# A change to a kernel

A Trainium2 kernel in Tile. Each change is traced through the code before it is run; then its result is given, and at the end why.

## The inputs

From the reference program:

~~~python
D_MODEL = 1024
BATCH = 1
SEQ = 1024
DEPTH = 1
CHUNK = 64
N_MEM = 256
NORM_EPS = 1e-6
RW_HEAD = 64
RW_HEADS = D_MODEL // RW_HEAD
RW_WIDTH = RW_HEADS * RW_HEAD
RW_DECAY_RANK = 64
RW_ICLR_RANK = 64
RW_GATE_RANK = 160
RW_LN_EPS = 64e-5
RW_COLS = 3 * RW_WIDTH + RW_DECAY_RANK + RW_ICLR_RANK + RW_GATE_RANK
RW_SPLITS = (RW_WIDTH, 2 * RW_WIDTH, 3 * RW_WIDTH,
             3 * RW_WIDTH + RW_DECAY_RANK,
             3 * RW_WIDTH + RW_DECAY_RANK + RW_ICLR_RANK)
HG_KEY = 128
HG_HEADS = D_MODEL // HG_KEY
HG_VAL = D_MODEL // HG_HEADS
HG_WIDTH = HG_HEADS * HG_KEY
HG_VWIDTH = HG_HEADS * HG_VAL
HG_COLS = 2 * HG_WIDTH + 2 * HG_VWIDTH
HG_SPLITS = (HG_WIDTH, 2 * HG_WIDTH, 2 * HG_WIDTH + HG_VWIDTH)
GATE_COLS = 2 * D_MODEL
IN_COLS = RW_COLS + HG_COLS + GATE_COLS
XA_HEADS = 4
XA_HEAD = D_MODEL // XA_HEADS
D_FF = ((8 * D_MODEL + 3 * 256 - 1) // (3 * 256)) * 256
kernel_name = 'rwkv7_hgrn2_griffin_merge_block'
_drawn_inputs = setup_inputs
def setup_inputs(seed: int = 0) -> dict:
    key = jax.random.key(seed)
    ks = iter(jax.random.split(key, 32))
    L, D = DEPTH, D_MODEL
    def nrm(shape, scale):
        return scale * jax.random.normal(next(ks), shape, jnp.float32)
    def gain(shape):
        return 1.0 + nrm(shape, 0.02)
    return {
        'x': nrm((BATCH, SEQ, D), 1.0),
        'mem': nrm((BATCH, N_MEM, D), 1.0),
        'norm_mix_g': gain((L, D)),
        'w_in': nrm((L, D, IN_COLS), D ** -0.5),
        'rw_mu': jax.random.uniform(next(ks), (L, RW_COLS), jnp.float32),
        'rw_w0': -1.0 + nrm((L, RW_WIDTH), 0.5),
        'rw_w2': nrm((L, RW_DECAY_RANK, RW_WIDTH), 0.5 * RW_DECAY_RANK ** -0.5),
        'rw_a0': nrm((L, RW_WIDTH), 0.1),
        'rw_a2': nrm((L, RW_ICLR_RANK, RW_WIDTH), 0.5 * RW_ICLR_RANK ** -0.5),
        'rw_g2': nrm((L, RW_GATE_RANK, RW_WIDTH), RW_GATE_RANK ** -0.5),
        'rw_k_k': 0.85 + nrm((L, RW_WIDTH), 0.02),
        'rw_k_a': gain((L, RW_WIDTH)),
        'rw_r_k': nrm((L, RW_HEADS, RW_HEAD), 0.1),
        'rw_ln_w': gain((L, RW_WIDTH)),
        'rw_ln_b': nrm((L, RW_WIDTH), 0.02),
        'hg_lb_logits': nrm((L + 1, HG_WIDTH), 0.5),
        'hg_norm_g': gain((L, HG_VAL)),
        'w_out': nrm((L, D, D), D ** -0.5),
        'norm_xa_g': gain((L, D)),
        'norm_mem_g': gain((L, D)),
        'xa_wq': nrm((L, D, D), D ** -0.5),
        'xa_wk': nrm((L, D, D), D ** -0.5),
        'xa_wv': nrm((L, D, D), D ** -0.5),
        'xa_wo': nrm((L, D, D), D ** -0.5),
        'norm_ffn_g': gain((L, D)),
        'ffn_w1': nrm((L, D, D_FF), D ** -0.5),
        'ffn_w3': nrm((L, D, D_FF), D ** -0.5),
        'ffn_w2': nrm((L, D_FF, D), D_FF ** -0.5),
        'norm_final_g': gain((D,)),
    }
def setup_inputs(seed=0):
    import zlib
    import numpy as np
    out = dict(_drawn_inputs(seed))
    spreads = {}
    factors = {'norm_mix_g': 3.561,
     'rw_w2': 2.93,
     'rw_a0': 3.72,
     'rw_k_k': 64.0,
     'rw_k_a': 8.0,
     'rw_ln_w': 64.0,
     'rw_ln_b': 64.0,
     'hg_lb_logits': 2.853,
     'hg_norm_g': 21.666,
     'norm_xa_g': 8.0,
     'norm_mem_g': 8.0,
     'norm_ffn_g': 22.387,
     'norm_final_g': 7.475}
    for name, (base, spread) in spreads.items():
        noise = np.random.default_rng([zlib.crc32(name.encode()), seed]).standard_normal(out[name].shape)
        drawn = base * np.exp(spread * noise) if base else spread * noise
        out[name] = __import__('jax').numpy.asarray(drawn.astype(out[name].dtype))
    for name, factor in factors.items():
        out[name] = (out[name] * factor).astype(out[name].dtype)
    return out
~~~

## The kernel

This version passes the check below. Parts that the changes do not touch are left out, as marked.

~~~python
import math
from contextlib import ExitStack
import concourse.bass as bass
import concourse.tile as tile
from concourse import mybir
from concourse.masks import make_identity
from concourse._compat import with_exitstack
F32 = mybir.dt.float32
F32R = mybir.dt.float32r
AF = mybir.ActivationFunctionType
ALU = mybir.AluOpType
AX = mybir.AxisListType
PSUM = bass.MemoryType.PSUM
DRAM = bass.MemoryType.DRAM
P = 128
D = 1024
S = 1024
KT = D // P
HALF = 512
NHALF = S // HALF
EPS = 1e-6
RW_LN_EPS = 64e-5
# ... lines 23 to 25 left out
HGC = 4096
@with_exitstack
def tile_trunk(ctx, tc, x, mem, norm_mix_g, w_in, rw_mu, rw_w0, rw_w2, rw_a0, rw_a2, rw_g2,
# ... lines 29 to 34 left out
    const = ctx.enter_context(tc.tile_pool(name="const", bufs=1))
# ... lines 36 to 41 left out
    nhalf = const.tile([P, 8], F32, name="nhalf")
# ... lines 43 to 54 left out
        at = 0
# ... lines 56 to 100 left out
    def rstd(dst, ss, tmp, n, inv, eps):
        nc.vector.tensor_scalar(tmp, ss, inv, eps, op0=ALU.mult, op1=ALU.add)
        nc.gpsimd.tensor_tensor(dst, tmp, nhalf[:, 0:n], op=ALU.pow)
    def split(hi, lo, src, hi_eng="act", lo_eng="pool"):
        if hi_eng == "act":
            nc.scalar.activation(hi, src, AF.Copy)
        else:
            nc.vector.tensor_copy(hi, src)
        e = nc.gpsimd if lo_eng == "pool" else nc.vector
        e.tensor_tensor(lo, src, hi.bitcast(F32), op=ALU.subtract)
    def load_split(pool, src, k0, n, hi, lo, step, bufs, alt=False, **eng):
# ... lines 112 to 114 left out
            raw = pool.tile([P, step, n], F32, tag="wraw", name="wraw", bufs=bufs)
# ... lines 116 to 123 left out
    def normalize(src, pool, junk=None):
# ... lines 125 to 127 left out
            junk = pool.tile([P, D], mybir.dt.bfloat16, tag="junk", name="junk", bufs=1)
# ... lines 129 to 133 left out
    def transpose_split(src, g, hi, lo, tsl, psp, tag="tr", k0=0, kn=KT):
# ... lines 135 to 158 left out
    vd_ = scratch("v_d", [S, D])
# ... lines 160 to 173 left out
    wpool = mix.enter_context(tpool(name="w_in", bufs=2))
    def load_w(col, n=P):
        hi = wpool.tile([P, KT, P], F32R, tag="whi", name="whi")
        lo = wpool.tile([P, KT, P], F32R, tag="wlo", name="wlo")
# ... lines 178 to 180 left out
    C = 128
    rst = const.tile([P, HALF], mybir.dt.bfloat16, name="rst128")
# ... lines 183 to 195 left out
        same = {}
# ... lines 197 to 213 left out
        nc.vector.tensor_tensor(diff, same[4], same[32], op=ALU.subtract)
# ... lines 215 to 226 left out
    def rw_prep(rctx):
        cp = rctx.enter_context(tpool(name="rp_c", bufs=1))
        fp = rctx.enter_context(tpool(name="rp_f", bufs=2))
# ... lines 230 to 283 left out
        def factors(j, h, tiles):
# ... lines 285 to 287 left out
            T = lambda name: fp.tile([P, HALF], F32, tag="tmp", name=name, bufs=9)
# ... lines 289 to 311 left out
            BK = fp.tile([P, 8, 2, 64], F32, tag="BK", name="BK")
# ... lines 313 to 352 left out
        with tpool(name="a0", bufs=2) as a0:
            flat = lambda t: t.rearrange("p c t -> p (c t)")
            bk = [flat(fp.tile([P, 8, P], F32, tag="BK", name="tok")) for _ in range(2)]
# ... lines 356 to 360 left out
            junk = vz[1][:, 0:HALF].bitcast(mybir.dt.bfloat16)
# ... lines 362 to 383 left out
            ms = [flat(fp.tile([P, 8, P], F32, tag="BK", name="tok")) for _ in range(NMT)]
# ... lines 385 to 406 left out
        for t, n in ((0, 128), (1, 32)):
# ... lines 408 to 411 left out
                w = tuple(wpool.tile([P, KT, P], F32R, tag=tg, name=tg) for tg in ("whi", "wlo"))
# ... lines 413 to 417 left out
            for h in range(NHALF):
# ... lines 419 to 422 left out
                if t == 0:
                    split(sh[:, hs], sl_[:, hs], xg)
                else:
                    nc.scalar.activation(sh[0:m, hs], xg[0:m, :], AF.Copy)
                    nc.vector.tensor_tensor(sh[32:64, hs], xg[32:64, :], sh[32:64, hs].bitcast(F32), op=ALU.subtract)
            sg.append((sh, sl_))
        next(pending.pop(0), None)
        for c in range(2):
            cs = slice(c * HALF, (c + 1) * HALF)
            raw = fp.tile([P, HALF], F32, tag="k", name="g2r", bufs=4)
            nc.sync.dma_start(out=raw, in_=rw_g2[0, 0:128, cs])
            gh = fp.tile([P, HALF], F32R, tag="g2h", name="g2h", bufs=1)
            gl = fp.tile([P, HALF], F32R, tag="g2l", name="g2l", bufs=1)
            split(gh, gl, raw)
            raw = fp.tile([P, HALF], F32, tag="k", name="g2r", bufs=4)
            for a in range(3):
                nc.sync.dma_start(out=raw[32 * a:32 * a + 32, :], in_=rw_g2[0, 128:160, cs])
            g3 = fp.tile([P, HALF], F32R, tag="g2s", name="g2s", bufs=1)
            nc.scalar.activation(g3[0:96, :], raw[0:96, :], AF.Copy)
            nc.vector.tensor_tensor(g3[64:96, :], raw[64:96, :], g3[64:96, :].bitcast(F32), op=ALU.subtract)
            for jj in range(4):
                fs = slice(jj * P, (jj + 1) * P)
                for h in range(NHALF):
# ... lines 446 to 450 left out
                    nc.scalar.activation(gt, ps, AF.Copy)
# ... lines 452 to 454 left out
    def mixing(mctx):
        cp = mctx.enter_context(tpool(name="mx_c", bufs=1))
        fp = mctx.enter_context(tpool(name="rc_f", bufs=1))
        jp = mctx.enter_context(tpool(name="rc_j", bufs=2))
# ... lines 459 to 464 left out
        H = [slice(64 * hh, 64 * hh + 64) for hh in range(2)]
        sc = gp.tile([P, 4, C], F32, name="sc")
        nc.gpsimd.memset(sc, 0.0)
        ARs = [cp.tile([P, 8, 4, 64], F32, name=f"AR{i}") for i in range(2)]
        for t in ARs:
            for hh in range(2):
                nc.gpsimd.memset(t[H[1 - hh], :, 1 + hh, :], 0.0)
        U = cp.tile([P, 8, 64], F32, name="U")
# ... lines 473 to 486 stand in the diff
            if r is None:
# ... lines 488 to 498 stand in the diff
                    return False
                locks.add(lock)
                return True
            return f
        NJ = 2 * (S // P)
# ... lines 504 to 527 stand in the diff
                    nc.sync.dma_start(out=AR[H[hh], c::2, 2 * hh:2 * hh + 2, :].rearrange("p j a t -> p j (a t)"),
                                      in_=ard[j0:j0 + 4, h, H[hh], c0 + c, :].rearrange("j p t -> p j t"))
            BK = fp.tile([P, 8, P], F32, tag="BK", name="BK")
            nc.sync.dma_start(out=BK.rearrange("p (j c) t -> p j (c t)", c=2),
# ... lines 532 to 538 stand in the diff
                pscs = [pw.tile([P, 4, 2, 64], F32, tag="w", name=f"psc{hh}") for hh in range(2)]
                for e in range(c4.start, c4.stop):
                    for hh in range(2):
                        nc.tensor.matmul(pscs[hh][:, e - c4.start, :, :].rearrange("p a t -> p (a t)"), BK[H[hh], e, :],
                                         AR[H[hh], e, 2 * hh:2 * hh + 2, :].rearrange("p a t -> p (a t)"),
                                         start=True, stop=True)
                for hh in range(2):
                    hs, ks_, psc = H[hh], H[1 - hh], pscs[hh]
# ... lines 547 to 572 stand in the diff
            Af = Aq.rearrange("p s t -> p (s t)")
            nc.vector.tensor_tensor(x, A2[:, :, 1, :], Af[:, 1:1024:66].unsqueeze(2).to_broadcast([P, 16, 32]),
                                    op=ALU.mult)
# ... lines 576 to 582 stand in the diff
                    pr = fp.tile([P, 8, 2, 32], F32, tag="pr", name="pr")
                    nc.vector.tensor_tensor(
# ... lines 585 to 597 stand in the diff
                    y1, y2 = slice(64 * hh, 64 * hh + 32), slice(64 * hh + 32, 64 * hh + 64)
                    nc.tensor.matmul(py[y2, e, :], BS[y1, e, 32:64], TT[y1, e, :], start=True, stop=True,
                                     tile_position=(y1.start, y2.start))
            flags.add(("py", n))
            Y = fp.tile([P, 8, 32], F32, tag="pr", name="Y")
            for hh in range(2):
                y2 = slice(64 * hh + 32, 64 * hh + 64)
                nc.scalar.activation(Y[y2], py[y2], AF.Copy)
            for d in (1, 0):
# ... lines 607 to 613 stand in the diff
                for hh in range(2):
                    y1, y2 = slice(64 * hh, 64 * hh + 32), slice(64 * hh + 32, 64 * hh + 64)
                    nc.tensor.matmul(pu[y1, e, :], Y[y2, e, :], U[y2, e, 32:64], start=True, stop=True,
                                     tile_position=(y2.start, y1.start))
            for hh in range(2):
                y1 = slice(64 * hh, 64 * hh + 32)
# ... lines 620 to 628 stand in the diff
                        for hh in range(2):
                            nc.vector.memset(Z[H[hh], 0::2, hh, :], 0.0)
                last = i == 7 and c == 1
                eL = eLall[:, j0:j0 + 4, h, c0 + c:c0 + c + 1].to_broadcast([P, 4, 64])
                for jj in range(4):
                    for hh in range(2):
                        nc.tensor.matmul(pr[H[hh], jj, :], AR[:, 2 * jj + c, 3 * hh, :], Z[:, 2 * jj + c, hh, :],
                                         start=True, stop=True)
                R = fp.tile([P, 4, 64], F32, tag="R", name="R")
                nc.scalar.activation(R, pr, AF.Copy)
                for jj in range(4):
                    for hh in range(2):
                        nc.tensor.matmul(po[H[c], jj, hh, :], AR[:, 2 * jj + c, 1 + hh, :],
                                         Z[:, 2 * jj + c, hh, :], start=jj + hh == 0, stop=False)
                if not last:
                    Se = fp.tile([P, 4, 64], F32, tag="Se", name="Se")
# ... lines 645 to 658 stand in the diff
                            nc.tensor.matmul(pS[H[hh], jj, :], BKTs[n][:, 2 * jj + c, H[hh]], Z[:, 2 * jj + c, hh, :],
                                             start=True, stop=True)
                for jj in range(4):
                    for hh in range(2):
                        nc.tensor.matmul(po[H[c], jj, hh, :], SR[:, 2 * jj + c, hh, :], Z[:, 2 * jj + c, hh, :],
                                         start=False, stop=jj + hh == 4)
                if not last:
                    Sx = fp.tile([P, 4, 64], F32, tag="Sx", name="Sx")
                    nc.vector.tensor_tensor(Sx, pS, eL, op=ALU.mult)
                    to = Z[:, 1::2, :, :] if c == 0 else states[n + 1][:, 0::2, :, :]
# ... lines 669 to 674 stand in the diff
            b8 = lambda n: st[:, n, :].unsqueeze(2).to_broadcast([P, 8, 64])
            nc.vector.tensor_reduce(st[:, 0, :].unsqueeze(2), o8, axis=AX.X, op=ALU.add)
# ... lines 677 to 700 stand in the diff
                for j in range(j0, j0 + 4):
                    ready(j, h, "a")
        parts = {}
        def ready(j, h, what):
# ... lines 705 to 731 stand in the diff
        TD = lambda name: gp.tile([P, HALF], F32, tag="td", name=name, bufs=3)
        B2 = lambda name: gp.tile([P, HALF], F32, tag=name, name=name, bufs=2)
        M_ = lambda name: gp.tile([P, HALF], F32, tag="m", name=name, bufs=4)
        act = nc.scalar.activation
        NU = KT
        HEAD = 48
        hstate = {}
        cs = [slice(c * C, (c + 1) * C) for c in range(4)]
        X = [{} for _ in range(NU)]
# ... lines 741 to 780 stand in the diff
                pt = pw.tile([P, 4, P], F32, tag="w", name="piv")
                for i in range(4):
# ... lines 783 to 847 stand in the diff
            khT = gp.tile([P, 4, C], F32, tag="khT", name="khT")
            act(khT, pkh, AF.Copy)
            psA = pw.tile([P, 4, C], F32, tag="w", name="psA")
            for c in range(4):
                nc.tensor.matmul(psA[:, c, :], kb[:, cs[c]], qb[:, cs[c]], start=True, stop=True)
            for hh in (64, 32):
                for c in range(4):
                    for o in range(0, C, 2 * hh):
                        a = c * C + o
                        nc.tensor.matmul(psA[o:o + hh, c, o + hh:o + 2 * hh], M[hh][:, a:a + hh],
# ... lines 858 to 873 stand in the diff
            for c in range(nS):
                nc.tensor.matmul(pS[:, c, :], khT[:, c, :], iv[:, 4 * h + c, :], start=True, stop=True)
            S0 = [None if h == 0 else hstate["S"]]
            for c in range(nS):
                Sn = gp.tile([P, C], F32, tag="S", name="Sh", bufs=5)
                if S0[-1] is None:
                    nc.vector.tensor_copy(Sn, pS[:, c, :])
                else:
# ... lines 882 to 888 stand in the diff
                if S0[c] is not None:
# ... lines 890 to 970 stand in the diff
    h1d = dram.tile([S, D], F32, name="h1_d")
    h2d = dram.tile([S, D], F32, name="h2_d")
    FF = ffn_w1.shape[2]
    FT = FF // P
    act1 = ctx.enter_context(tpool(name="act1", bufs=1))
    def act(pool):
        return tuple(pool.tile([P, KT, HALF], F32R, tag=n, name=n) for n in ("ah", "al"))
    def attention_block(xctx):
# ... lines 979 to 989 left out
        W = 256
        def load_w(src, col, lo_eng=None):
            s3 = src[0, :, col:col + W].rearrange("(k p) c -> p k c", p=P)
            w = []
            for k in range(0, KT, 2):
                raw = rp.tile([P, 2, W], F32, tag="wraw", name="wraw")
                nc.sync.dma_start(out=raw, in_=s3[:, k:k + 2, :])
                hi, lo = (wp.tile([P, 2, W], F32R, tag=n, name=n) for n in ("whi", "wlo"))
                split(hi, lo, raw, lo_eng=lo_eng or ("pool", "dve")[k // 2 % 2])
                w += [(hi[:, n, :], lo[:, n, :]) for n in range(2)]
            return w
        Kh = kp.tile([P, KT, NM], F32R, name="Kh")
        Kl = kp.tile([P, KT, NM], F32R, name="Kl")
        Vh = vp.tile([P, NMT, D], F32R, name="Vh")
        Vl = vp.tile([P, NMT, D], F32R, name="Vl")
# ... lines 1005 to 1010 left out
        mT = [[mT[e][k // 4][:, k % 4, :] for k in range(KT)] for e in range(2)]
        for c in range(D // W):
            w = w0 if c == 0 else load_w(xa_wk, c * W)
            for t in range(2):
                ps = pp.tile([P, HALF], F32, tag="proj", name="pk")
                for k in range(KT):
                    mm3(ps[:, 0:NM], w[k][0][:, t * P:(t + 1) * P], w[k][1][:, t * P:(t + 1) * P],
                        mT[0][k], mT[1][k], k == 0, k == KT - 1)
# ... lines 1019 to 1049 left out
        for h in range(NHALF):
            a = act((act0, act1)[h])
            for k in range(KT):
                raw = hp.tile([P, HALF], F32, tag="h", name="yraw")
# ... lines 1054 to 1067 left out
        def weights(h, hd):
            w = load_w(xa_wq, hd * HD)
            qh = hp.tile([P, 2, HALF], F32R, tag="h", name="qh")
            ql = hp.tile([P, 2, HALF], F32R, tag="h", name="ql")
            for t in range(2):
                ps = pp.tile([P, HALF], F32, tag="proj", name="pq")
                for k in range(KT):
                    mm3(ps, w[k][0][:, t * P:(t + 1) * P], w[k][1][:, t * P:(t + 1) * P],
                        xaT[h][0][:, k, :], xaT[h][1][:, k, :], k == 0, k == KT - 1)
                nc.scalar.activation(qh[:, t, :], ps, AF.Copy)
                nc.vector.tensor_tensor(ql[:, t, :], ps, qh[:, t, :].bitcast(F32), op=ALU.subtract)
                yield
            p = hp.tile([P, 4, NM], F32, tag="h", name="p")
            st = sp.tile([P, 3, 4], F32, tag="sm", name="sm")
            for i2 in range(2):
                ps = px.tile([P, 2, NM], F32, tag="x", name="psc")
                for n in range(2):
                    ts_ = slice((2 * i2 + n) * P, (2 * i2 + n + 1) * P)
                    for t in range(2):
                        mm3(ps[:, n, :], qh[:, t, ts_], ql[:, t, ts_], Kh[:, 2 * hd + t, :], Kl[:, 2 * hd + t, :],
                            t == 0, t == 1)
                mx = st[:, 0, 2 * i2:2 * i2 + 2]
                nc.vector.tensor_reduce(mx.unsqueeze(2), ps, axis=AX.X, op=ALU.max)
                nc.vector.tensor_scalar(mx, mx, -1.0 / 16, None, op0=ALU.mult)
                for n in range(2):
                    i = 2 * i2 + n
                    nc.scalar.activation(p[:, i, :], ps[:, n, :], AF.Exp, scale=1.0 / 16, bias=st[:, 0, i:i + 1],
                                         accum_out=st[:, 1, i:i + 1])
            nc.vector.reciprocal(st[:, 2, :], st[:, 1, :])
            for i in range(4):
                nc.vector.tensor_scalar(p[:, i, :], p[:, i, :], st[:, 2, i:i + 1], None, op0=ALU.mult)
            yield p
# ... lines 1100 to 1145 left out
    fp = ctx.enter_context(tpool(name="f_f", bufs=1))
# ... lines 1147 to 1152 left out
    def load_w13(src, col):
        hi = wp.tile([P, KT, P], F32R, tag="whi", name="whi")
        lo = wp.tile([P, KT, P], F32R, tag="wlo", name="wlo")
# ... lines 1156 to 1167 left out
    ILAST = 3
    for h in range(NHALF):
# ... lines 1170 to 1188 left out
        for c in range(2):
            cs = slice(c * HALF, (c + 1) * HALF)
            acc = [pw.tile([P, HALF], F32, tag=f"acc{i}", name=f"acc{i}") for i in range(4)]
            w2 = {}
            for f in range(FT):
                raw = wp.tile([P, HALF], F32, tag="wraw", name="w2raw")
# ... lines 1195 to 1197 left out
                if f < FT - ILAST:
                    steps = [(i, f) for i in range(4)]
                elif f == FT - 1:
                    steps = [(i, g) for i in range(4) for g in range(FT - ILAST, FT)]
                else:
                    steps = []
# ... lines 1204 to 1216 left out
            for i in range(4):
# ... lines 1218 to 1220 left out
                junk = sp.tile([P, HALF], mybir.dt.bfloat16, tag="junkf", name="junkf", bufs=1)
# ... lines 1222 to 1251 left out
~~~

## The check

Each version is built for the chip and then run in the instruction-level simulator with its race detector on. The run must end, and the outputs must be finite and agree with the reference within bounds. A version can fail by a data race, a semaphore race, a deadlock, NaN or inf, wrong values, a read of memory that it has not written, or a refusal by the build. The simulator fills memory that was never written with NaN and refuses most reads of bytes that still belong to an earlier tile. Tile gives a tile its slot at its first write; tiles of one tag take their slots in the order in which the code first writes them, while other ready work may be reordered; a deadlock over slots is found when the kernel is built. The race detector takes semaphore waits and drains, with what follows from them, as order. Queue order serves between TensorE's matmuls and transposes, except in the row-tile case below; on another engine it does not order a compute instruction's write after an earlier compute instruction's read, whatever the distance. It also counts as data races, when nothing orders them, two engines on one PSUM bank and 32-partition quadrant, reads included; two matmuls from different row tiles of one tiling mode into one bank and quadrant; and two Pool instructions in which different Q7 cores both read or both write the same 16 partitions, the cores being counted from each operand's start partition. A wait on an engine's compute instruction covers its earlier compute instructions. Most reads of SBUF or PSUM bytes last written under another tensor's name are refused, padding included.

## Change 1, to the kernel above

~~~diff
--- before.py
+++ after.py
@@ -473,14 +473,15 @@
         for hh in range(2):
             nc.gpsimd.memset(U[64 * hh + 32:64 * hh + 64, :, 0:32], 0.0)
         cm = pc.tile([P, 2, 4, 64], F32, name="cm")
-        now, at = -12, 0
+        slot, at, clock = -12, 0, 0.0
+        SLOT = 1.37
         procs = []
         locks, flags = set(), set()
-        def pe(slot=0, after=1, cond=None):
-            return True, slot, after, cond
-        def on(slot=0, after=1, cond=None):
-            return False, slot, after, cond
-        def start(gen, prio=0):
+        def pe(took, after=1.6, first=-99, cond=None):
+            return took, after, first, cond
+        def on(after=1.3, first=-99, cond=None):
+            return 0, after, first, cond
+        def start(gen, prio=0.0):
             resume([prio, len(procs), gen, None])
         def resume(p):
             r = next(p[2], None)
@@ -488,11 +489,11 @@
                 if p in procs:
                     procs.remove(p)
                 return
-            p[3] = (r[0], max(r[1], now + r[2]), r[3])
+            p[3] = (r[0], clock + r[0] * 0 + r[1], r[2], r[3])
             if p not in procs:
                 procs.append(p)
         def due(p):
-            return p[3][1] <= now and (p[3][2] is None or p[3][2]())
+            return p[3][1] <= clock and p[3][2] <= slot and (p[3][3] is None or p[3][3]())
         def free(lock):
             def f():
                 if lock in locks:
@@ -504,24 +505,21 @@
         PERIOD = 21
         steps = [0] * (NJ + 2)
         states, BKTs = {}, {}
-        loaded = set()
         lnws = {}
         def bkt(n, o, BK):
             BKT = BKTs[n] = jp.tile([P, 8, P], F32, tag="BKT", name="BKT")
             for q in range(2):
-                yield pe(o + 8 + 4 * q)
+                yield pe(0.5, 1.0, o + 8 + 4 * q)
                 pbk = pw.tile([P, 4, P], F32, tag="w", name="pbk")
                 for e in range(4):
                     nc.tensor.transpose(pbk[:, e, :], BK[:, 4 * q + e, :], ident)
                 nc.scalar.activation(BKT[:, 4 * q:4 * q + 4, :], pbk, AF.Copy)
-            loaded.remove(n)
+            locks.remove("BK")
         def job(n):
             o = PERIOD * n
             j0, h, i, c0 = 4 * (n // 8), n % 8 // 4, n % 8, 2 * (n % 4)
-            if n >= 2:
-                yield on(o - 8, 0, lambda: steps[n - 2] >= 4)
-            yield on(0, 0, lambda: not loaded)
-            loaded.add(n)
+            yield on(0, o - 8, lambda: n < 2 or steps[n - 2] >= 4)
+            yield on(0, -99, free("BK"))
             AR = ARs[n % 2]
             for hh in range(2):
                 for c in range(2):
@@ -532,7 +530,8 @@
                               in_=bkd[j0:j0 + 4, h, :, c0:c0 + 2, :].rearrange("j p c t -> p j (c t)"))
             m = lambda rows, e: keep[rows, e, :].unsqueeze(1).to_broadcast([rows.stop - rows.start, 4, 64])
             for b, c4 in enumerate((slice(0, 4), slice(4, 8))):
-                yield pe(o + 1 + 3 * b, 2, lambda: (n < 2 or steps[n - 2] >= 6) and (n < 1 or ("py", n - 1) in flags))
+                yield pe(1.3, 3.5, o + 1 + 3 * b,
+                         lambda: (n < 2 or steps[n - 2] >= 6) and (n < 1 or ("py", n - 1) in flags))
                 if b == 0:
                     SR = jp.tile([P, 8, 2, 64], F32, tag="SR", name="SR")
                     BS = fp.tile([P, 8, 64], F32, tag="BS", name="BS")
@@ -547,26 +546,22 @@
                     nc.vector.tensor_tensor(BS[hs, c4, :], psc[hs, :, hh, :], m(hs, 0), op=ALU.mult)
                     nc.vector.tensor_tensor(AR[ks_, c4, 3 * hh, :], psc[ks_, :, hh, :], m(ks_, 0), op=ALU.mult)
                     nc.vector.tensor_tensor(SR[:, c4, hh, :], psc[:, :, 1 - hh, :], m(slice(0, P), 1), op=ALU.mult)
+            yield on(2.5)
             Ad = dram.tile([32, 32, 32], F32, tag="Ad", name="Ad", bufs=2)
             for d in range(2):
                 for hh in range(2):
                     r0 = 64 * hh + 32 * d
                     nc.sync.dma_start(out=Ad[2 * hh + d::4, :, :].rearrange("c s t -> s c t"),
                                       in_=BS[r0:r0 + 32, :, 32 * d:32 * d + 32])
-            yield on(0, 2)
+            start(bkt(n, o, BK), 0.5)
+            yield on(3.0)
             Aq = fp.tile([P, 32, 32], F32, tag="Aq", name="Aq")
             nc.sync.dma_start(out=Aq.rearrange("p s t -> p (s t)"),
                               in_=Ad.rearrange("b s t -> b (s t)").unsqueeze(0).to_broadcast([4, 32, 1024]))
             Tq = fp.tile([P, 8, 32], F32, tag="Tq", name="Tq")
             nc.sync.dma_start(out=Tq.rearrange("p c t -> p (c t)"),
                               in_=eye_d.unsqueeze(1).to_broadcast([4, 32, 256]))
-            start(bkt(n, o, BK), 0)
-            Z = states[n] = jp.tile([P, 8, 2, 64], F32, tag="Z", name="Z")
-            v5 = vd_[i * P:(i + 1) * P, j0 * P:(j0 + 4) * P].rearrange("(c p) (j q f) -> p j c q f", p=64, q=2, f=64)
-            for hh in range(2):
-                for c in range(2):
-                    nc.sync.dma_start(out=Z[H[1 - hh], c::2, hh, :], in_=v5[:, :, c, hh, :])
-            yield on(o + 9, 0, lambda: n < 1 or ("pu", n - 1) in flags)
+            yield on(3.0, -99, lambda: n < 1 or ("pu", n - 1) in flags)
             pr = fp.tile([P, 8, 2, 32], F32, tag="pr", name="pr")
             A2 = Aq.rearrange("p (m r) t -> p m r t", r=2)
             x = pr.rearrange("p c r s -> p (c r s)").rearrange("p (m t) -> p m t", t=32)
@@ -576,7 +571,7 @@
             nc.vector.tensor_tensor(A2[:, :, 0, :], A2[:, :, 0, :], x, op=ALU.add)
             nc.gpsimd.memset(Af[:, 0:1024:33], 1.0)
             for k, ms in enumerate(((15, 14, 13), (12, 11), (10, 9), (8, 7), (6,), (5,), (4,), (3,), (2,), (1,), (0,))):
-                yield on(o + 10 + k)
+                yield on(1.6)
                 for mm in ms:
                     s, i0 = 2 * mm, mm // 2
                     ni, nt = 8 - i0, 32 - s
@@ -585,13 +580,21 @@
                         pr[:, 0:ni, :, 0:nt], Tq[:, i0:, s:].unsqueeze(2).to_broadcast([P, ni, 2, nt]),
                         Aq[:, s:s + 2, s:].unsqueeze(1).to_broadcast([P, ni, 2, nt]), op=ALU.mult)
                     nc.vector.tensor_reduce(Tq[:, i0:, s:s + 2].unsqueeze(3), pr[:, 0:ni, :, 0:nt], axis=AX.X, op=ALU.add)
+                if k == 5:
+                    Z = states[n] = jp.tile([P, 8, 2, 64], F32, tag="Z", name="Z")
+                    v5 = vd_[i * P:(i + 1) * P, j0 * P:(j0 + 4) * P].rearrange("(c p) (j q f) -> p j c q f", p=64, q=2,
+                                                                              f=64)
+                    for hh in range(2):
+                        for c in range(2):
+                            nc.sync.dma_start(out=Z[H[1 - hh], c::2, hh, :], in_=v5[:, :, c, hh, :])
+            yield on(0.9)
             Td = dram.tile([P, 8, 32], F32, tag="Td", name="Td", bufs=2)
             nc.sync.dma_start(out=Td.rearrange("(q i g) e t -> g e q i t", q=4, g=4).rearrange("g e q i t -> (g e) (q i) t"),
                               in_=Tq.rearrange("p i t -> p (i t)"))
-            yield on()
+            yield on(2.6)
             TT = fp.tile([P, 8, 32], F32, tag="TT", name="TT")
             nc.sync.dma_start(out=TT, in_=Td)
-            yield pe(0, 3, lambda: n == 0 or steps[n - 1] >= 5)
+            yield pe(0.8, 3.4, -99, lambda: n == 0 or steps[n - 1] >= 5)
             py = pw.tile([P, 8, 32], F32, tag="w", name="py")
             for e in range(8):
                 for hh in range(2):
@@ -607,7 +610,7 @@
                 for hh in range(2):
                     r0 = 64 * hh + 32 * d
                     nc.vector.transpose(U[r0:r0 + 32, :, 32 * d:32 * d + 32], TT[r0:r0 + 32, :, :])
-            yield pe(o + 26, 2)
+            yield pe(0.8, 2.8)
             flags.add(("pu", n))
             pu = pw.tile([P, 8, 32], F32, tag="w", name="pu")
             for e in range(8):
@@ -620,9 +623,8 @@
                 nc.scalar.activation(U[y1, :, 32:64], pu[y1], AF.Copy)
             po = None
             pr, pa, pS = cm[:, 0, :, :], cm[:, 1, :, :], cm[:, 0, :, :]
-            o += 24
             for c in range(2):
-                yield pe(o + 11 * c, 2, lambda: n == 0 or steps[n - 1] >= 7)
+                yield pe(1.6, 0 if c == 0 else 3.2, o + (25, 35)[c], lambda: n == 0 or steps[n - 1] >= 7)
                 if c == 0:
                     po = po_.tile([P, 4, 2, 64], F32, tag="o", name="po")
                     if i == 0:
@@ -645,14 +647,14 @@
                     for hh in range(2):
                         nc.gpsimd.tensor_tensor(Se[H[hh]], Z[H[hh], c::2, hh, :], eL[H[hh]], op=ALU.mult)
                 steps[n] += 1
-                yield pe(o + 11 * c + 4 - c, 2)
+                yield pe(0.8, 2.4, o + (28, 38)[c])
                 for jj in range(4):
                     for hh in range(2):
                         nc.tensor.matmul(pa[H[hh], jj, :], U[H[hh], 2 * jj + c, :], R[H[hh], jj, :], start=True, stop=True)
                 for hh in range(2):
                     nc.scalar.activation(Z[H[hh], c::2, hh, :], pa[H[hh]], AF.Copy)
                 steps[n] += 1
-                yield pe(o + 11 * c + 7 - c, 2)
+                yield pe(1.5, 2.8, o + (31, 41)[c], lambda: c == 0 or last or n + 1 in states)
                 if not last:
                     for jj in range(4):
                         for hh in range(2):
@@ -669,6 +671,7 @@
                     for hh in range(2):
                         nc.vector.tensor_tensor(to[H[hh], :, hh, :], Sx[H[hh]], Se[H[hh]], op=ALU.add)
                 steps[n] += 1
+            yield on(1.0)
             st = fp.tile([P, 4, 8], F32, tag="st", name="st", bufs=2)
             xc = fp.tile([P, 8, 64], F32, tag="xc", name="xc")
             o8 = po.rearrange("p i h v -> p (i h) v")
@@ -677,24 +680,29 @@
             nc.vector.tensor_scalar(st[:, 0, :], st[:, 0, :], 1.0 / 64, None, op0=ALU.mult)
             nc.vector.tensor_tensor(xc, o8, b8(0), op=ALU.subtract)
             steps[n] += 1
-            yield on(0, 0, free("zb"))
+            yield on(0, -99, free("zb"))
             if i == 0:
                 lnws[0] = fp.tile([P, HALF], F32, tag="lnw", name="lnw")
                 nc.sync.dma_start(out=lnws[0], in_=rw_ln_w[0, j0 * P:(j0 + 4) * P].partition_broadcast(P))
             lnw = lnws[0]
             zb = fp.tile([P, HALF], F32, tag="zb", name="zb")
             nc.sync.dma_start(out=zb, in_=zd[i * P:(i + 1) * P, j0 * P:(j0 + 4) * P])
-            for e in range(8):
-                junk = fp.tile([P, 64], mybir.dt.bfloat16, tag="junk", name="junk")
-                nc.scalar.activation(junk, xc[:, e, :], AF.Square, accum_out=st[:, 1, e:e + 1])
-            yield on(0, 2)
-            rstd(st[:, 3, :], st[:, 1, :], st[:, 2, :], 8, 1.0 / 64, RW_LN_EPS)
+            for q in range(2):
+                yield on(1.7)
+                for e in range(4 * q, 4 * q + 4):
+                    junk = fp.tile([P, 64], mybir.dt.bfloat16, tag="junk", name="junk")
+                    nc.scalar.activation(junk, xc[:, e, :], AF.Square, accum_out=st[:, 1, e:e + 1])
+            yield on(2.0)
+            nc.vector.tensor_scalar(st[:, 2, :], st[:, 1, :], 1.0 / 64, RW_LN_EPS, op0=ALU.mult, op1=ALU.add)
+            yield on(0.4)
+            nc.gpsimd.tensor_tensor(st[:, 3, :], st[:, 2, :], nhalf[:, 0:8], op=ALU.pow)
             nc.gpsimd.tensor_tensor(xc, xc, b8(3), op=ALU.mult)
-            yield on(0, 2)
+            yield on(2.0)
             xf = xc.rearrange("p e v -> p (e v)")
             nc.gpsimd.tensor_tensor(xf, xf, lnw, op=ALU.mult)
+            yield on(1.4)
             nc.gpsimd.tensor_tensor(xf, xf, zb, op=ALU.add)
-            yield on()
+            yield on(1.8)
             nc.sync.dma_start(out=yad[i * P:(i + 1) * P, j0 * P:(j0 + 4) * P], in_=xf)
             locks.remove("zb")
             if i % 4 == 3:
@@ -705,27 +713,28 @@
             d = parts.setdefault((j, h), set())
             d.add(what)
             if len(d) == 3:
-                start(merge(j, h), 4)
+                start(merge(j, h), 6.0)
         def spill(j, h, what, t):
             nc.sync.dma_start(out=(sad if what == "s" else sbd)[j, h], in_=t)
             ready(j, h, what)
         def merge(j, h):
-            yield on(0, 3, free("merge"))
-            yield on(0, 0, free("zb"))
+            yield on(4.0, -99, free("merge"))
+            yield on(0, -99, free("zb"))
             ya = fp.tile([P, 4, P], F32, tag="zb", name="mya")
             y = fp.tile([P, HALF], F32, tag="msa", name="msa")
             yb = fp.tile([P, HALF], F32, tag="msb", name="msb")
             nc.sync.dma_start(out=ya, in_=tok3(yad, h, j * P, P))
             nc.sync.dma_start(out=y, in_=sad[j, h])
             nc.sync.dma_start(out=yb, in_=sbd[j, h])
-            yield pe(0, 3)
+            yield pe(0.5, 5.0)
             pt = pw.tile([P, 4, P], F32, tag="w", name="pya")
             for i in range(4):
                 nc.tensor.transpose(pt[:, i, :], ya[:, i, :], ident)
             nc.vector.tensor_tensor(y, pt.rearrange("p i t -> p (i t)"), y, op=ALU.mult)
-            nc.gpsimd.tensor_tensor(y, y, yb, op=ALU.add)
             locks.remove("zb")
             yield on()
+            nc.gpsimd.tensor_tensor(y, y, yb, op=ALU.add)
+            yield on(1.8)
             nc.sync.dma_start(out=yd[j, h], in_=y)
             locks.remove("merge")
         T = lambda name: gp.tile([P, HALF], F32, tag="t", name=name, bufs=2)
@@ -741,40 +750,49 @@
         def ev_k(j, h, ps):
             k, b = X[j]["k", h], X[j]["b", h] = B2("k"), B2("b")
             act(k, ps, AF.Sigmoid)
+            yield on()
             nc.vector.tensor_scalar(k, k, vd(OM_LB, j), vd(LB, j), op0=ALU.mult, op1=ALU.add)
             nc.vector.tensor_scalar(b, k, 1e-18, None, op0=ALU.max)
+            flags.add(("k", j, h))
         def ev_q(j, h, ps):
             t = TD("sgq")
             q = X[j]["q", h] = B2("q")
             act(t, ps, AF.Sigmoid)
+            yield on()
             nc.vector.tensor_tensor(q, ps, t, op=ALU.mult)
+            flags.add(("q", j, h))
         def ev_s(j, h, ps):
             t = TD("sgs")
             s = X[j]["sb", h] = B2("sb")
             act(t, ps, AF.Sigmoid)
+            yield on()
             nc.vector.tensor_tensor(s, ps, t, op=ALU.mult)
         def ev_g(j, h, ps):
             t, s = TD("sgg"), X[j]["sb", h]
             act(t, ps, AF.Sigmoid)
+            yield on()
             nc.gpsimd.tensor_tensor(s, s, t, op=ALU.mult)
+            flags.add(("sb", j, h))
         def ev(name):
             def f(j, h, ps):
                 t = X[j][name, h] = TD(name)
                 act(t, ps, AF.Copy)
+                yield on()
+                flags.add((name, j, h))
             return f
         def logs(j):
-            yield on(HEAD * j + 16, 0, lambda: ("ev_q", j, 1) in flags)
+            yield on(0, HEAD * j + 16, lambda: all((n, j, h) in flags for n in "kq" for h in range(NHALF)))
             for h in range(NHALF):
-                k, b = X[j]["k", h], X[j]["b", h]
-                act(b, b, AF.Ln)
-                nc.gpsimd.tensor_scalar(k, k, -1.0, 1.0, op0=ALU.mult, op1=ALU.add)
-            nc.vector.tensor_tensor_scan(X[j]["b", 0], rst, X[j]["b", 0], 0.0, op0=ALU.mult, op1=ALU.add)
-            yield on()
-            nc.vector.tensor_tensor_scan(X[j]["b", 1], rst, X[j]["b", 1], 0.0, op0=ALU.mult, op1=ALU.add)
-            flags.add(("logs", j))
+                act(X[j]["b", h], X[j]["b", h], AF.Ln)
+                nc.gpsimd.tensor_scalar(X[j]["k", h], X[j]["k", h], -1.0, 1.0, op0=ALU.mult, op1=ALU.add)
+            for h in range(NHALF):
+                yield on(2.6 if h == 0 else 1.3)
+                nc.vector.tensor_tensor_scan(X[j]["b", h], rst, X[j]["b", h], 0.0, op0=ALU.mult, op1=ALU.add)
+                flags.add(("b", j, h))
         def ivt(j):
             for h in range(NHALF):
-                yield pe(HEAD * j + 21 + 4 * h, 0, lambda: ("it", h) in X[j] and hstate.get("done", 0) >= NHALF * j)
+                yield pe(0.5, 0, HEAD * j + 21 + 4 * h,
+                         lambda: ("it", j, h) in flags and hstate.get("done", 0) >= NHALF * j)
                 if h == 0:
                     iv = X[j]["iv"] = gp.tile([P, 8, P], F32, tag="iv", name="iv")
                 it = X[j]["it", h]
@@ -783,65 +801,70 @@
                     nc.tensor.transpose(pt[:, i, :], it[:, i * P:(i + 1) * P], ident)
                 act(iv[:, 4 * h:4 * h + 4, :], pt, AF.Copy)
         def gate_a(j):
-            yield on(HEAD * j + 51, 0, lambda: ("sa", 1) in X[j])
+            yield on(0, HEAD * j + 50, lambda: ("sa", j, 1) in flags)
             g = TD("g")
             nc.sync.dma_start(out=g, in_=gd[j, 0])
-            yield on()
+            yield on(2.6)
             for h in range(NHALF):
                 act(X[j]["sa", h], X[j]["sa", h], AF.Sigmoid)
             for h in range(NHALF):
-                yield on(0, 1)
+                yield on(1.6)
                 t = X[j]["sa", h]
                 nc.gpsimd.tensor_tensor(t, t, g, op=ALU.mult)
-                yield on()
+                yield on(1.6)
                 spill(j, h, "s", t)
                 if h == 0:
-                    yield on(0, 2)
+                    yield on(2.6)
                     g = TD("g")
                     nc.sync.dma_start(out=g, in_=gd[j, 1])
-                    yield on()
+                    yield on(1.6)
+            flags.add(("gate", j))
         def hgrn(j, h):
             s0 = HEAD * j + (18 if h == 0 else 30 if j == NU - 1 else 40)
-            yield on(s0, 0, lambda: hstate.get("done", 0) == NHALF * j + h and ("logs", j) in flags)
+            yield on(1.3, s0, lambda: hstate.get("done", 0) == NHALF * j + h and ("b", j, h) in flags)
             b, k, q = (X[j][n, h] for n in "bkq")
             eb = T("eb")
             act(eb, b, AF.Exp)
+            kh = T("kh")
+            for c in range(4):
+                act(kh[:, cs[c]], b[:, cs[c]], AF.Exp, scale=-1.0, bias=b[:, c * C + C - 1:c * C + C])
+            yield on()
             el = gp.tile([P, 4], F32, tag="el", name="el", bufs=2)
             nc.gpsimd.tensor_copy(el, eb[:, C - 1::C])
             qe = gp.tile([P, HALF], F32, tag="qe", name="qe")
             nc.gpsimd.tensor_tensor(qe, q, eb, op=ALU.mult)
-            kh = T("kh")
-            for c in range(4):
-                act(kh[:, cs[c]], b[:, cs[c]], AF.Exp, scale=-1.0, bias=b[:, c * C + C - 1:c * C + C])
-            nc.vector.tensor_tensor(kh, kh, k, op=ALU.mult)
-            yield on()
             b4 = b.rearrange("p (n t) -> p n t", t=4)
             d = T("d")
             nc.vector.tensor_tensor(d.rearrange("p (n t) -> p n t", t=4), b4,
                                     b4[:, :, 1:2].to_broadcast([P, HALF // 4, 4]), op=ALU.subtract)
+            yield on()
             qb, kb = M_("qb"), M_("kb")
             act(qb, d, AF.Exp)
             act(kb, d, AF.Exp, scale=-1.0)
-            nc.vector.tensor_tensor(qb, qb, q, op=ALU.mult)
-            nc.gpsimd.tensor_tensor(kb, kb, k, op=ALU.mult)
+            nc.vector.tensor_tensor(kh, kh, k, op=ALU.mult)
             def level(n, hh):
                 blk = lambda ap: ap.rearrange("p (n t) -> p n t", t=2 * hh)
                 nb = HALF // (2 * hh)
-                m = M_(f"m{hh}")
+                m = M[hh] = M_(f"m{hh}")
                 b3, m3, k3, q3 = blk(b), blk(m), blk(k), blk(q)
                 ref = b3[:, :, hh - 1:hh].to_broadcast([P, nb, hh])
                 e1, e2 = (nc.vector, nc.gpsimd) if n % 2 else (nc.gpsimd, nc.vector)
                 e1.tensor_tensor(m3[:, :, 0:hh], ref, b3[:, :, 0:hh], op=ALU.subtract)
                 e2.tensor_tensor(m3[:, :, hh:], b3[:, :, hh:], ref, op=ALU.subtract)
+                yield on()
                 act(m, m, AF.Exp)
+                yield on()
                 e1.tensor_tensor(m3[:, :, 0:hh], m3[:, :, 0:hh], k3[:, :, 0:hh], op=ALU.mult)
                 e2.tensor_tensor(m3[:, :, hh:], m3[:, :, hh:], q3[:, :, hh:], op=ALU.mult)
-                return m
+                flags.add(("m", j, h, hh))
             M = {}
+            yield on(1.9)
+            nc.vector.tensor_tensor(qb, qb, q, op=ALU.mult)
+            nc.gpsimd.tensor_tensor(kb, kb, k, op=ALU.mult)
             for n, hh in enumerate((64, 32)):
-                yield on()
-                M[hh] = level(n, hh)
-            yield pe(0, 2)
+                start(level(n, hh), 2.0)
+                yield on(1.6)
+            yield pe(2.5, 2.0, -99, lambda: ("m", j, h, 32) in flags)
             pkh = pw.tile([P, 4, C], F32, tag="w", name="pkh")
             for c in range(4):
                 nc.tensor.transpose(pkh[:, c, :], kh[:, cs[c]], ident)
@@ -858,16 +881,17 @@
                                          M[hh][:, a + hh:a + 2 * hh], start=True, stop=True)
             nc.vector.copy_predicated(sc, mk[0].unsqueeze(1).to_broadcast([P, 4, C]), psA)
             for n, hh in enumerate((16, 8, 4)):
-                yield on()
-                M[hh] = level(n, hh)
-            flags.add(("free", j, h))
+                yield on(1.6)
+                start(level(n, hh), 2.0)
             for hh in (16, 8, 4):
-                yield pe()
+                yield pe(0.95, 1.6, -99, lambda: ("m", j, h, hh) in flags)
+                if hh == 4:
+                    flags.add(("free", j, h))
                 psl = pw.tile([P, 4, C], F32, tag="w", name="psl")
                 for c in range(4):
                     nc.tensor.matmul(psl[:, c, :], M[hh][:, cs[c]], M[hh][:, cs[c]], start=True, stop=True)
                 nc.vector.copy_predicated(sc, mk[hh].unsqueeze(1).to_broadcast([P, 4, C]), psl)
-            yield pe()
+            yield pe(0.95)
             iv = X[j]["iv"]
             pS = pw.tile([P, 4, C], F32, tag="w", name="pSh")
             nS = 3 if h == NHALF - 1 else 4
@@ -882,7 +906,7 @@
                     nc.vector.scalar_tensor_tensor(Sn, S0[-1], el[:, c:c + 1], pS[:, c, :], op0=ALU.mult, op1=ALU.add)
                 S0.append(Sn)
             hstate["S"] = S0[-1]
-            yield pe(0, 3)
+            yield pe(1.8, 3.6)
             po = ph.tile([P, 4, C], F32, tag="o", name="poh")
             for c in range(4):
                 nc.tensor.matmul(po[:, c, :], sc[:, c, :], iv[:, 4 * h + c, :], start=True, stop=S0[c] is None)
@@ -890,81 +914,92 @@
                     nc.tensor.matmul(po[:, c, :], qe[:, cs[c]], S0[c], start=False, stop=True)
             hstate["done"] = NHALF * j + h + 1
             st = gp.tile([P, 3, 4], F32, tag="sth", name="sth", bufs=2)
+            yield on()
             for c in range(4):
                 junk = gp.tile([P, C], mybir.dt.bfloat16, tag="junkh", name="junkh")
                 act(junk, po[:, c, :], AF.Square, accum_out=st[:, 0, c:c + 1])
-            yield on()
-            rstd(st[:, 2, :], st[:, 0, :], st[:, 1, :], 4, 1.0 / C, EPS)
-            yield on()
+            yield on(2.2)
+            nc.vector.tensor_scalar(st[:, 1, :], st[:, 0, :], 1.0 / C, EPS, op0=ALU.mult, op1=ALU.add)
+            yield on(0.4)
+            nc.gpsimd.tensor_tensor(st[:, 2, :], st[:, 1, :], nhalf[:, 0:4], op=ALU.pow)
+            yield on(1.6)
             y = gp.tile([P, 4, C], F32, tag="yn", name="yn")
             nc.vector.tensor_tensor(y, po, st[:, 2, :].unsqueeze(2).to_broadcast([P, 4, C]), op=ALU.mult)
-            yield pe(0, 2, lambda: ("ev_g", j, h) in flags)
+            yield pe(0.5, 2.0, -99, lambda: ("sb", j, h) in flags)
             pt = pw.tile([P, 4, C], F32, tag="w", name="pyb")
             for c in range(4):
                 nc.tensor.transpose(pt[:, c, :], y[:, c, :], ident)
             sb = X[j]["sb", h]
             nc.vector.scalar_tensor_tensor(sb, pt.rearrange("p c t -> p (c t)"), gnc, sb, op0=ALU.mult, op1=ALU.mult)
-            yield on()
+            yield on(1.8)
             spill(j, h, "b", sb)
+            flags.add(("out", j, h))
         units = []
         for j in range(NU):
-            for col, f in ((D, ev_k), (0, ev_q), (2 * D, ev("it")), (3 * D, ev_s), (HGC + D, ev_g),
-                           (HGC, ev("sa"))):
+            for col, f in ((D, ev_k), (0, ev_q), (2 * D, ev("it")), (3 * D, ev_s), (HGC + D, ev_g), (HGC, ev("sa"))):
                 units += [(RWC + col + j * P, j, h, f) for h in range(NHALF)]
         W = {}
         def weights(c):
             col = units[2 * c][0]
-            hi = wpool.tile([P, KT, P], F32R, tag="whi", name="whi")
-            lo = wpool.tile([P, KT, P], F32R, tag="wlo", name="wlo")
-            W[c] = hi, lo
             s3 = w_in[0, :, col:col + P].rearrange("(k p) c -> p k c", p=P)
             raws = []
-            yield on(8 * c - 13, 0, free("raw"))
+            yield on(0, 8 * c - 13, free("raw"))
             for k in (0, 4):
                 raws.append(wpool.tile([P, 4, P], F32, tag="wraw", name="wraw", bufs=2))
                 nc.sync.dma_start(out=raws[-1], in_=s3[:, k:k + 4, :])
             for k in (0, 4):
-                yield on(8 * c - 8 + k // 2, 2, lambda: at >= 8 * c - 8)
-                split(hi[:, k:k + 4, :], lo[:, k:k + 4, :], raws[k // 4])
-            yield on(0, 2)
+                yield on(3.0 if k == 0 else 1.6, 8 * c - 8 + k // 2, lambda: at >= 8 * c - 8)
+                if k == 0:
+                    hi = wpool.tile([P, KT, P], F32R, tag="whi", name="whi")
+                    lo = wpool.tile([P, KT, P], F32R, tag="wlo", name="wlo")
+                    W[c] = hi, lo
+                act(hi[:, k:k + 4, :], raws[k // 4], AF.Copy)
+                yield on(0.7)
+                nc.gpsimd.tensor_tensor(lo[:, k:k + 4, :], raws[k // 4], hi[:, k:k + 4, :].bitcast(F32), op=ALU.subtract)
+            flags.add(("w", c))
+            yield on(2.0)
             locks.remove("raw")
         with tc.manual_schedule(engines=ORDERED):
             for c in range(2):
-                start(weights(c), 5)
+                start(weights(c), 5.0)
             for n in range(NJ):
-                start(job(n), 0)
+                start(job(n), 0.0)
             for j in range(NU):
-                start(logs(j), 2)
-                start(ivt(j), 2)
+                start(logs(j), 2.0)
+                start(ivt(j), 2.0)
                 for h in range(NHALF):
-                    start(hgrn(j, h), 2)
-                start(gate_a(j), 3)
+                    start(hgrn(j, h), 2.0)
+                start(gate_a(j), 3.0)
             while procs or at < 4 * len(units):
                 u, quarter = divmod(at, 4)
-                ready_ = sorted((p for p in procs if p[3][0] and p[3][1] <= now), key=lambda p: (p[3][1] + 2 * p[0], p[1]))
-                p = next((p for p in ready_ if due(p)), None)
+                waiting = sorted((p for p in procs if p[3][0]), key=lambda p: (p[3][1] + 2 * p[0], p[1]))
+                p = next((p for p in waiting if due(p)), None)
                 if p is not None:
+                    clock += p[3][0]
                     resume(p)
-                if now >= 0 and u < len(units):
+                idle = True
+                if slot >= 0 and u < len(units):
                     col, j, h, f = units[u]
-                    if quarter < 3 or f is not ev_k or j == 0 or ("free", j - 1, h) in flags:
+                    held = {ev_k: ("free", j - 1, h), ev_q: ("gate", j - 1), ev_s: ("out", j - 1, h)}.get(f)
+                    if ("w", u // 2) in flags and (quarter < 3 or j == 0 or held is None or held in flags):
+                        idle = False
                         if quarter == 0:
                             if h == 0 and u // 2 + 2 < len(units) // 2:
-                                start(weights(u // 2 + 2), 5)
+                                start(weights(u // 2 + 2), 5.0)
                             running = pp.tile([P, HALF], F32, tag="proj", name="pproj")
                         w = W[u // 2]
                         sl = slice(h * HALF, (h + 1) * HALF)
                         for k in range(2 * quarter, 2 * quarter + 2):
                             mm3(running, w[0][:, k, :], w[1][:, k, :], uh[:, k, sl], ul[:, k, sl], k == 0, k == KT - 1)
+                        at += 1
                         if quarter == 3:
-                            f(j, h, running)
-                            flags.add((f.__name__, j, h))
-                        at += 1
-                for p in list(procs):
+                            start(f(j, h, running), -1.0)
+                for p in sorted(procs, key=lambda p: p[1]):
                     if p in procs and not p[3][0] and due(p):
                         resume(p)
-                now += 1
-                assert now < 1000, [(p[0], p[1], p[3][:2]) for p in procs]
+                slot += 1
+                clock += SLOT
+                assert slot < 1000, [(p[0], p[1], p[3][:3]) for p in procs]
     with ExitStack() as mctx:
         mixing(mctx)
     mix.close()
~~~

### Trace

1. The diff, hunk by hunk.
- Scheduler: `now` becomes `slot` (start -12) plus a float `clock`. `pe` and `on` now yield (took, after, first, cond), and `due` tests clock, slot and cond.
- `bkt`/`job`: the set `loaded` becomes the lock "BK". All yields are re-timed, `start(bkt(...))` moves up, and `Z` is allocated and loaded at `k == 5`. The last c-stage gains the condition `n + 1 in states`.
- Job tail: `rstd` is split into its DVE and Pool halves, with extra yields.
- `merge`: the Pool add moves after `locks.remove("zb")`.
- `ev_*` become generators, all but `ev_s` with a flag. `logs`, `ivt` and `gate_a` follow those flags.
- `hgrn`: the order of `kh`, `qe` and `d` changes, and `level` becomes a process that sets ("m", j, h, hh).
- `weights`: `whi`/`wlo` are allocated late, and a flag ("w", c) is added.
- Main loop: three evictions are held by flags. No tile shape, pool or bufs changes.

2. Protocol. Is `due` with a lock called twice, or on a process that is not then resumed? The PE search takes only `p[3][0]` nonzero, and every `free(...)` sits in an `on`, whose took is 0. The on-loop resumes at once when `due` is true, so a lock is taken exactly when its holder runs. Argument positions: `on(0, o - 8, lambda...)` is after, first, cond; `pe(0.5, 1.0, o + 8 + 4 * q)` is took, after, first. All fit.

3. Names. `loaded`, `now` and `ready_` have no reader left in the printed lines. `idle` is written only. `running` is set at quarter 0 before any `mm3`.

4. Job buffers. AR is two fixed tiles. Job n reloads ARs[n % 2] once `steps[n - 2] >= 4`; the count is 3 after c=0 and 4 after the AR matmuls of c=1, so those reads are already issued. SR, BKT and Z(n-2) are last read by the c=1 `pS` and SR matmuls, just before step 6. Job n passes `steps[n - 2] >= 6` at its b stages, ahead of `start(bkt)` and `k == 5`. BS and Aq of n-1 are read before flag ("py", n-1), which the b stages require.

5. The "BK" lock. Job 0 takes it at slot -8 and `bkt(0)` returns it after its second quarter, near slot 12. Job 1 asks from slot 13. Can job n+2 overtake n+1? It needs `steps[n] >= 4`, later than n+1's condition, and ties go by `p[1]`, which grows with n at the start. The holder waits only on older jobs, so no cycle forms.

6. Late Z. Job n at c=1 writes `states[n + 1][:, 0::2, :, :]`. Before the change the Z tile was made early; now it could be absent, a KeyError. The new `lambda: c == 0 or last or n + 1 in states` closes that.

Can the wait be circular? Job n+1 reaches k=5 after ("py", n), ("pu", n) and `steps[n - 1] >= 6`, all earlier than job n's c=1 third stage. Its later condition `steps[n] >= 5` is met by the second stage of c=1. For n=7 and n=15, `last` is true, and Z of job 8 gets its zero rows from the memset at i == 0. The Z DMA covers `H[1 - hh]` and the state write `H[hh]`, so every row has a writer.

7. U, Y, pr and TT. `pr` of n shares its tag with `Y` of n-1. The yield before `pr` needs ("pu", n-1). That flag is added before the `pu` matmuls but in the same resume, so no other process comes between. U(n) is written after `steps[n - 1] >= 5`, past the last `pa` read.

8. Tail. `xc` has one buffer. Could job n write it before the tail of n-1 is emitted, so that a DVE wait blocks that tail's own later DVE op? Job n's c=0 waits for `steps[n - 1] >= 7`, then six PE stages follow with afters near 2.4 to 3.2, about 14 clocks. The tail needs about 11 clocks plus any wait for "zb". By `first`, xc tiles lie 21 slots apart. A merge holds "zb" for its 5.0 plus PE queueing, with key +12, so the margin narrows but nominally holds.

`zb` and `lnw` change only under the lock. `merge` frees "zb" after the transposes, and its Pool add touches only `msa` and `msb`, still under "merge".

9. `hgrn`, levels. The psA stage waits only for ("m", j, h, 32) yet reads M[64]. Is level 64 finished? It starts in slot s and its two 1.3 waits end at s+1 and s+2, as a slot adds at least 1.37. Level 32 starts at s+1 or later and also needs two slots, so its flag comes at s+3 at the earliest. M[64] is multiplied first.

The late-bound `hh` in the later lambda keeps its value while the loop is suspended there. Tag "m" has 4 buffers: qb, kb, m64, m32, then m16, m8, m4 reuse qb, kb, m64, all read in the psA resume. Tag "t" has 2: eb, kh, then d over eb, whose readers `el` and `qe` are issued above d.

10. k, b, q, sb. ev_k(j, h) is held until ("free", j-1, h), set when all five levels are done. ev_q writes q(j, h), whose slot was q(j-1, h), but is held by "gate" instead. Units run in order, so both ev_k units, and thus both free flags, precede it. ev_s waits for ("out", j-1, h), after the sb spill.

11. Tag "td", 3 buffers: sgq0 A, sgq1 B, it0 C, it1 A, sgs0 B, sgs1 C, sgg0 A. Could sgs1 be emitted before `ivt` reads it0? ivt needs done >= 2j; sgs1 needs ("out", j-1, 1), at least 1.3+2.2+0.4+1.6+2.0+1.8 clocks after that done. The first ivt half has a due time from the start, so its key is smallest and it goes in the next slot. The second half has four more slots before sgg0. g0 follows sa1, and g1 follows the spill of sa0; the next sgq is held by "gate".

12. `proj`. ev_q and ev_s read `ps` a second time one slot later, after the next unit's first matmuls are emitted. The bufs of `pp` are left out. Even with one buffer, the DVE read depends only on an earlier ACT result, so it needs nothing from the waiting matmuls.

13. Weights. whi(c) is first written when `at >= 8 * c - 8`. The last reader, unit 2(c-2)+1, ends at at = 8c-8 exactly. Matmuls need ("w", c), set after the second half's `lo`. The "raw" lock outlasts both reads of `wraw`.

14. Legality and size. The split `rstd` keeps its engines: DVE for the affine, Pool for `pow`, both on SBUF. The Trainium skill's PSUM page bars GpSimd from PSUM; the moved Pool ops read `sb`, `t`, `xc`, `y` and `yb` among others, all SBUF. No allocation grows. Slots needed are about 384 to 450 against `assert slot < 1000`.

15. Weighing. Tile supplies the semaphores, so the danger is emission order: a slot reused before its last reader is emitted, or a value read before its writer. Most of the reuses traced have a flag or count ahead of them; some, `xc` and the second `it` half among them, are timing-only. The riskiest new access is job n's write into Z of n+1, closed by `n + 1 in states`. The forecast is a pass, with a slot deadlock as the remaining risk.

Verdict before the run: it passes the check (chance of passing: 80 in 100).

### Result

The version passed the check. It also gave the right result on a Trainium2 chip.

## Why change 1 passed

A near version deadlocked:

~~~text
DeadlockException: Deadlock detected!
Tile wraw_5022 (needed by I-5023, InstDMACopy from kernel.py::949) is waiting for a slot of tag 'wraw' (without tag= or offset=, a tile's tag is its name) of pool 'w_in' (bufs=2); all of that tag's slots are held by wraw_4748, wraw_4750.
Tile k_4898 (needed by I-4900, InstActivation from kernel.py::752) is waiting for a slot of tag 'k' (without tag= or offset=, a tile's tag is its name) of pool 'hg_f' (bufs=2); all of that tag's slots are held by k_3833, k_4653.
Tile psc1_4980 (needed by I-4982, InstMatmult from kernel.py::541) is waiting for a slot of tag 'w' of pool 'mx_pw' (bufs=3); all of that tag's slots are held by psc0_4979, psl_4966, pu_4904.
[cut]
~~~

From that version to this one:

~~~diff
--- before.py
+++ after.py
@@ -819,4 +819,5 @@
                     nc.sync.dma_start(out=g, in_=gd[j, 1])
                     yield on(1.6)
+            flags.add(("gate", j))
         def hgrn(j, h):
             s0 = HEAD * j + (18 if h == 0 else 30 if j == NU - 1 else 40)
@@ -883,7 +884,8 @@
                 yield on(1.6)
                 start(level(n, hh), 2.0)
-            flags.add(("free", j, h))
             for hh in (16, 8, 4):
                 yield pe(0.95, 1.6, -99, lambda: ("m", j, h, hh) in flags)
+                if hh == 4:
+                    flags.add(("free", j, h))
                 psl = pw.tile([P, 4, C], F32, tag="w", name="psl")
                 for c in range(4):
@@ -932,4 +934,5 @@
             yield on(1.8)
             spill(j, h, "b", sb)
+            flags.add(("out", j, h))
         units = []
         for j in range(NU):
@@ -939,7 +942,4 @@
         def weights(c):
             col = units[2 * c][0]
-            hi = wpool.tile([P, KT, P], F32R, tag="whi", name="whi")
-            lo = wpool.tile([P, KT, P], F32R, tag="wlo", name="wlo")
-            W[c] = hi, lo
             s3 = w_in[0, :, col:col + P].rearrange("(k p) c -> p k c", p=P)
             raws = []
@@ -950,4 +950,8 @@
             for k in (0, 4):
                 yield on(3.0 if k == 0 else 1.6, 8 * c - 8 + k // 2, lambda: at >= 8 * c - 8)
+                if k == 0:
+                    hi = wpool.tile([P, KT, P], F32R, tag="whi", name="whi")
+                    lo = wpool.tile([P, KT, P], F32R, tag="wlo", name="wlo")
+                    W[c] = hi, lo
                 act(hi[:, k:k + 4, :], raws[k // 4], AF.Copy)
                 yield on(0.7)
@@ -977,5 +981,6 @@
                 if slot >= 0 and u < len(units):
                     col, j, h, f = units[u]
-                    if ("w", u // 2) in flags and (quarter < 3 or f is not ev_k or j == 0 or ("free", j - 1, h) in flags):
+                    held = {ev_k: ("free", j - 1, h), ev_q: ("gate", j - 1), ev_s: ("out", j - 1, h)}.get(f)
+                    if ("w", u // 2) in flags and (quarter < 3 or j == 0 or held is None or held in flags):
                         idle = False
                         if quarter == 0:
~~~

The tightest place is the reuse of tag `k`, two buffers, by the next head. `level` is now a process: it emits its subtractions, yields, emits `act(m, m, AF.Exp)`, yields, and only then multiplies by `k3`. In the near version `flags.add(("free", j, h))` ran in the same resume as the `start(level(n, hh), 2.0)` of `hh` 4, when that level's Exp and `k3` read were still unemitted. The held `ev_k` could then emit `act(k, ps, AF.Sigmoid)` first. That activation waits for a `k` slot whose last reader needs an Exp queued behind it on ACT.

The message shows this wait: `k_4898`, needed by an InstActivation, with `k_3833` and `k_4653` holding both slots. The message does not name which head owns each. The `wraw` wait is likely a consequence, since the split also runs on ACT; `psl_4966` and `psc1_4980` likely follow too.

This version sets the flag at `if hh == 4:`, after passing `("m", j, h, hh) in flags` for 16, 8 and 4, so those levels' `k` reads are emitted; 32 was awaited before psA, and 64 precedes it by slot timing. The deciding rule comes from the code and the message: a reuse must not be emitted ahead of the old tile's last reader when that reader needs something queued behind the reuse.

The trace in hindsight. The forecast was right. Step 10 decided it: `ev_k` is held until ("free", j-1, h), "set when all five levels are done", which the near run shows to be needed. Step 15 ranked `n + 1 in states` as the riskiest instead.

False: step 8, "six PE stages follow". After the `steps[n - 1] >= 7` stage five follow, with afters 2.4 + 2.8 + 3.2 + 2.4 + 2.8 = 13.6, so "about 14 clocks" stands.

False by one slot: step 5, "Job 0 takes it at slot -8". The loop resumes an `on` process at most once a slot, and `on(0, o - 8, ...)` and the yield with `free("BK")` are two yields, so job 0 takes the lock at slot -7 and job 1 first tests it at slot 14. The argument of step 5 is unchanged.

Step 12 met the left-out bufs of `pp` and argued around them. The pass settles the timing margins of steps 8, 9 and 11 for this schedule only; other timing constants are not run.

To carry over. When an inline helper becomes a process that yields, check that any flag releasing its input buffers is set after the process's last read is emitted, not where the process is started.
